# A change to a kernel

A Trainium2 kernel in raw Bass for eight cores. Each change is traced through the code before it is run; then its result is given, and at the end why.

## The inputs

From the reference program:

~~~python
D_MODEL = 2048
BATCH = 8
SEQ = 2048
DEPTH = 1
HEAD_DIM = 64
N_Q_HEADS = D_MODEL // HEAD_DIM
N_KV_HEADS = 4
GQA_GROUP = N_Q_HEADS // N_KV_HEADS
WINDOW = 128
GLA_HEADS = 4
GLA_DK = (D_MODEL // 2) // GLA_HEADS
GLA_DV = D_MODEL // GLA_HEADS
GLA_GATE_RANK = 16
GLA_GATE_NORMALIZER = 16.0
GLA_CHUNK = 64
FFN_HIDDEN = ((8 * D_MODEL // 3 + 255) // 256) * 256
RMS_EPS = 1e-6
MASK_VALUE = -1e30
IN_WIDTHS = (
    N_Q_HEADS * HEAD_DIM,
    N_KV_HEADS * HEAD_DIM,
    N_KV_HEADS * HEAD_DIM,
    GLA_HEADS * GLA_DK,
    GLA_HEADS * GLA_DK,
    GLA_HEADS * GLA_DV,
    GLA_GATE_RANK,
    GLA_HEADS * GLA_DV,
    D_MODEL,
    D_MODEL,
)
D_IN = sum(IN_WIDTHS)
kernel_name = "hybrid_swa_sink_gla_swiglu_block"
def setup_inputs(seed: int = 0) -> dict:
    key = jax.random.key(seed)
    ks = jax.random.split(key, 14)
    f32 = jnp.float32
    def normal(k, shape, scale):
        return jax.random.normal(k, shape, f32) * scale
    return {
        "x": jax.random.normal(ks[0], (BATCH, SEQ, D_MODEL), f32),
        "norm1_w": 1.0 + normal(ks[1], (DEPTH, D_MODEL), 0.02),
        "w_in": normal(ks[2], (DEPTH, D_MODEL, D_IN), D_MODEL ** -0.5),
        "gla_gate_w2": normal(ks[3], (DEPTH, GLA_GATE_RANK, GLA_HEADS * GLA_DK), GLA_GATE_RANK ** -0.5),
        "gla_gate_b": normal(ks[4], (DEPTH, GLA_HEADS * GLA_DK), 0.02),
        "attn_sinks": normal(ks[5], (DEPTH, N_Q_HEADS), 0.5),
        "gla_norm_w": 1.0 + normal(ks[6], (DEPTH, GLA_DV), 0.02),
        "w_out": normal(ks[7], (DEPTH, D_MODEL, D_MODEL), D_MODEL ** -0.5),
        "norm2_w": 1.0 + normal(ks[8], (DEPTH, D_MODEL), 0.02),
        "w_ffn_gate": normal(ks[9], (DEPTH, D_MODEL, FFN_HIDDEN), D_MODEL ** -0.5),
        "w_ffn_up": normal(ks[10], (DEPTH, D_MODEL, FFN_HIDDEN), D_MODEL ** -0.5),
        "w_ffn_down": normal(ks[11], (DEPTH, FFN_HIDDEN, D_MODEL), FFN_HIDDEN ** -0.5),
        "final_norm_w": 1.0 + normal(ks[12], (D_MODEL,), 0.02),
    }
~~~

## The kernel

This version passes the check below. Parts that the changes do not touch are left out, as marked.

~~~python
import numpy as np
import concourse.bass as bass
import concourse.mybir as mybir
from collections import deque
from concourse.bass_utils import run_bass_kernel_spmd
F32 = mybir.dt.float32
BF16 = mybir.dt.bfloat16
AF = mybir.ActivationFunctionType
ALU = mybir.AluOpType
D = 2048
T = 2048
HT = 1024
NTL = HT // 128
KC = D // 128
FF = 5632
HC = FF // 128
DIN = 12816
O_AQ, O_AK, O_AV, O_GQ, O_GK, O_GV, O_GLR, O_GR, O_GA, O_GB = (
    0, 2048, 2304, 2560, 3584, 4608, 6656, 6672, 8720, 10768)
EPS = 1e-6
NEG = -30000.0
KB = 1024
CELL = 256
RING = 4
PIECES = (15, 15, 14)
ENGS = ("pe", "act", "dve", "pool", "sp")
class Op:
    __slots__ = ("eng", "fn", "deps", "chan", "inc", "signal", "count", "is_dma", "seq")
class Sched:
    def __init__(self, nc):
        self.nc = nc
        self.streams = {e: [] for e in ENGS}
        self.last_w = {}
        self.readers = {}
        self.chan_ops = {}
        self.final_waits = []
    def op(self, eng, fn, reads=(), writes=(), dma=False, chan=None):
        o = Op()
        o.eng = eng
        o.fn = fn
        o.is_dma = dma
        o.inc = 16 if dma else 1
        o.chan = ("dma", chan) if dma else eng
        o.signal = bool(dma)
        o.count = None
        best = {}
        def add(d):
            if (not d.is_dma) and (not dma) and d.eng == eng and eng == "pe":
                return
            b = best.get(d.chan)
            if b is None or d.seq > b.seq:
                best[d.chan] = d
        for r in reads:
            w = self.last_w.get(r)
            if w is not None:
                add(w)
            if isinstance(r, tuple) and r[0] == "ps":
                for rd in self.readers.get(r, {}).values():
                    if rd.eng != eng:
                        add(rd)
        for r in writes:
            w = self.last_w.get(r)
            if w is not None:
                add(w)
            for rd in self.readers.get(r, {}).values():
                add(rd)
        o.deps = list(best.values())
        lst = self.chan_ops.setdefault(o.chan, [])
        o.seq = len(lst)
        lst.append(o)
        wset = set(writes)
        for r in wset:
            self.last_w[r] = o
            self.readers[r] = {}
        for r in reads:
            if r not in wset:
                self.readers.setdefault(r, {})[o.chan] = o
        self.streams[eng].append(o)
        return o
    def finalize_on(self, eng, ops):
        self.final_waits.append((eng, list(ops)))
    def emit(self):
# ... lines 83 to 92 left out
        for chan, ops in self.chan_ops.items():
# ... lines 94 to 100 left out
            if any_sig:
                sems[chan] = nc.alloc_semaphore(name="sm%d" % nsem)
                nsem += 1
        finals = {}
        for eng, ops in self.final_waits:
            finals.setdefault(eng, []).extend(ops)
        handles = {"pe": "tensor", "act": "scalar", "dve": "vector", "pool": "gpsimd", "sp": "sync"}
        with nc.Block() as block:
            for e in ENGS:
# ... lines 110 to 113 left out
                def body(engine, stream=stream, fin=fin):
                    known = {}
                    for o in stream:
                        for d in o.deps:
                            if known.get(d.chan, 0) >= d.count:
                                continue
                            engine.wait_ge(sems[d.chan], d.count)
                            known[d.chan] = d.count
                        ins = o.fn(engine)
                        if o.signal:
                            ins.then_inc(sems[o.chan], o.inc)
                    for d in fin:
                        if known.get(d.chan, 0) >= d.count:
                            continue
                        engine.wait_ge(sems[d.chan], d.count)
                        known[d.chan] = d.count
                block_fn = {"pe": block.tensor, "act": block.scalar, "dve": block.vector, "pool": block.gpsimd,
                            "sp": block.sync}[e]
                block_fn(body)
class Buf:
    def __init__(self, nc, name, base, off, shape, dt):
# ... lines 135 to 144 left out
        if len(shape) == 1:
            self.ap = flat
        elif len(shape) == 2:
            self.ap = flat.rearrange("p (a b) -> p a b", a=shape[0])
        else:
            self.ap = flat.rearrange("p (a b c) -> p a b c", a=shape[0], b=shape[1])
        self.end = off + n * self.es
    def k(self, r0=0, r1=None, c0=0, c1=None):
        r1 = self.rows if r1 is None else r1
        c1 = self.w if c1 is None else c1
        out = []
        for r in range(r0, r1):
            b0 = self.off + (r * self.w + c0) * self.es
            b1 = self.off + (r * self.w + c1) * self.es
            out.extend(range(b0 // CELL, (b1 + CELL - 1) // CELL))
        return out
    def f(self, c0, c1):
        b0 = self.off + c0 * self.es
        b1 = self.off + c1 * self.es
        return list(range(b0 // CELL, (b1 + CELL - 1) // CELL))
    @property
    def all(self):
        return self.f(0, self.n)
def build_nc():
    nc = bass.Bass("TRN2", target_bir_lowering=False)
    S = Sched(nc)
    def din(name, shape):
        return nc.dram_tensor(name, list(shape), F32, kind="ExternalInput").ap()
# ... lines 173 to 187 left out
    out = nc.dram_tensor("out", [T, D], F32, kind="ExternalOutput").ap()
    hd = nc.dram_tensor("hd", [T, D], F32, kind="Internal").ap()
    w2d = nc.dram_tensor("w2d", [96, 1024], BF16, kind="Internal").ap()
    sd = nc.dram_tensor("sd", [4, 128, 1024], F32, kind="Internal").ap()
# ... lines 192 to 196 left out
    TOTAL = 212736
    base = (nc.sbuf_base + 63) // 64 * 64
    cur = [0]
    seen = {}
    def alloc(name, shape, dt, at=None):
        seen[name] = seen.get(name, 0) + 1
        nm = "%s%d" % (name, seen[name])
        if at is None:
            at = cur[0]
            b = Buf(nc, nm, base, at, shape, dt)
            cur[0] = (b.end + CELL - 1) // CELL * CELL
        else:
            b = Buf(nc, nm, base, at, shape, dt)
        assert b.end <= TOTAL, (shape, at, b.end)
        return b
    identb = alloc("identb", [128], BF16)
    nw = alloc("nw", [2, KC], F32, at=256)
    sink = alloc("sink", [32], F32, at=384)
# ... lines 215 to 225 left out
    wsl = [alloc("wsl", [KC, 512], BF16) for _ in range(RING)]
    X = alloc("X", [KC, HT], BF16)
    mT = alloc("mT", [KC, HT], BF16)
    M0 = cur[0]
    MSZ = TOTAL - M0
    assert MSZ >= 75 * KB + 512, MSZ
    ffT = alloc("ffT", [HC, HT], BF16, at=mT.off)
    yX = alloc("yX", [4, D], F32, at=X.off)
    W0 = M0 + 56 * KB
    assert ffT.end <= W0
    c = M0
    kT = [alloc("kT", [HT], BF16, at=M0 + o_ * KB) for o_ in (44, 46, 36, 38)]
    vT = alloc("vT", [NTL, 256], BF16, at=c + 8 * KB)
    a_sel = alloc("a_sel", [8, 128], F32, at=c + 12 * KB)
    a_P = [alloc("a_P", [8, 128], BF16, at=c + (16 + 2 * j) * KB) for j in range(2)]
    a_q = [alloc("a_q", [4, 512], BF16, at=M0 + 40 * KB), alloc("a_q", [4, 512], BF16, at=c + 20 * KB)]
    a_sg = [alloc("a_sg", [4, 512], BF16, at=c + 32 * KB), alloc("a_sg", [4, 512], BF16, at=c + 24 * KB)]
    a_tmp = [alloc("a_tmp", [512], F32, at=c + (28 + 2 * j) * KB) for j in range(2)]
    a_pc = alloc("a_pc", [8, 128], BF16, at=c)
    a_pp = alloc("a_pp", [8, 128], BF16, at=c + 2 * KB)
    a_sm = [alloc("a_sm", [2, 8], F32, at=c + 4 * KB + 256 * j) for j in range(4)]
    a_sd = [alloc("a_sd", [5, 8], F32, at=c + 5 * KB + 256 * j) for j in range(4)]
    nsink = alloc("nsink", [32], F32, at=c + 6 * KB)
    Sst = [alloc("Sst", [2, 512], F32, at=c + 4 * KB * j) for j in range(2)]
    Sbf = [alloc("Sbf", [2, 512], BF16, at=c + 8 * KB + 2 * KB * j) for j in range(2)]
    g_v = [alloc("g_v", [512], BF16, at=c + (12 + j) * KB) for j in range(4)]
    g_rs = [alloc("g_rs", [512], BF16, at=c + (16 + j) * KB) for j in range(4)]
    g_tmp = [alloc("g_tmp", [512], F32, at=c + (20 + 2 * j) * KB) for j in range(2)]
    g_S2 = [alloc("g_S2", [512], F32, at=c + (24 + 2 * j) * KB) for j in range(2)]
    g_G = [alloc("g_G", [512], BF16, at=c + (28 + j) * KB) for j in range(2)]
    g_ktok = [alloc("g_ktok", [256], BF16, at=c + 30 * KB + 512 * j) for j in range(2)]
    g_attm = [alloc("g_attm", [128], BF16, at=c + 31 * KB + 256 * j) for j in range(2)]
    g_sc = [alloc("g_sc", [3, 2, 8], F32, at=M0 + 75 * KB + 256 * j) for j in range(2)]
    qd = alloc("qd", [2, HT], BF16, at=M0 + 40 * KB)
    ki = alloc("ki", [2, HT], BF16, at=M0 + 44 * KB)
    eg = alloc("eg", [2, 512], F32, at=M0 + 48 * KB)
    ei = alloc("ei", [2, 512], F32, at=M0 + 52 * KB)
    gm_ = alloc("gm_", [2, 512], F32, at=M0 + 56 * KB)
    gl_ = alloc("gl_", [2, 512], F32, at=M0 + 60 * KB)
    w2S = alloc("w2S", [HT], BF16, at=M0 + 64 * KB)
    glrS = alloc("glrS", [HT], BF16, at=M0 + 66 * KB)
    gst = [alloc("gst", [96], BF16, at=M0 + 68 * KB + 256 * j) for j in range(2)]
    gr = [alloc("gr", [2, 64], F32, at=M0 + 69 * KB + 512 * j) for j in range(2)]
    wt = [alloc("wt", [HT], F32, at=M0 + 48 * KB + 4 * KB * j) for j in range(2)]
    wp = [alloc("wp", [HT], BF16, at=M0 + 56 * KB + 2 * KB * j) for j in range(3)]
    gnws = alloc("gnws", [512], F32, at=M0 + 72 * KB)
    scanm = alloc("scanm", [512], BF16, at=M0 + 74 * KB)
    hboff = [48, 52, 32, 36, 40, 44, 24, 28]
    hb = [alloc("hb", [D], BF16, at=M0 + o_ * KB) for o_ in hboff]
    hsl = [alloc("hsl", [512], F32, at=W0 + 3 * KB + 2 * KB * j) for j in range(4)]
    hw = [alloc("hw", [512], F32, at=W0 + 3 * KB + 2 * KB * j) for j in range(8)]
    silu = [alloc("silu", [512], BF16, at=W0 + KB * j) for j in range(3)]
    xnr = [alloc("xnr", [D], BF16, at=W0 + 11 * KB + 4 * KB * j) for j in range(2)]
    fnw_sb = alloc("fnw_sb", [D], F32, at=W0 + 11 * KB)
    xn0 = [alloc("xn0", [D], BF16, at=M0 + 4 * KB * j) for j in range(9)]
    ps = [nc.alloc_psum_tensor("ps%d" % i, [128, 512], F32) for i in range(3)]
    psS = nc.alloc_psum_tensor("psS", [128, 4, 512], F32)
    ps += [psS[:, i, :] for i in range(4)]
    ps.append(nc.alloc_psum_tensor("ps7", [128, 512], F32))
    pools = {"m": [0, 1, 2], "s": [3, 4, 5, 6, 7]}
    pix = {"m": 0, "s": 0}
    def bank(p):
        lst = pools[p]
        b = lst[pix[p] % len(lst)]
        pix[p] += 1
        return b
    def trview(b):
        return ps[b][:, 0:256].bitcast(BF16).rearrange("p (a b) -> p a b", a=4)
    stc = [0]
    def scol():
        j = stc[0] % 64
        stc[0] += 1
        return stat.ap[:, j:j + 1], [("st", j)]
    wlist = []
    WQ = {"issued": 0, "used": 0}
    def wkeys(slot, part, nparts):
        return [("w", slot, q) for q in range(4) if q % nparts == part]
    def issue_load():
        i = WQ["issued"]
        if i >= len(wlist):
            return
        slot = i % RING
        parts = wlist[i]
        for p, (dst_fn, src) in enumerate(parts):
            S.op("pool", (lambda e, dst_fn=dst_fn, src=src, slot=slot: e.dma_start(out=dst_fn(wsl[slot].ap), in_=src)),
                 writes=wkeys(slot, p, len(parts)), dma=True, chan=("w", slot, p))
        WQ["issued"] = i + 1
    def take():
        i = WQ["used"]
        WQ["used"] = i + 1
        return i % RING
    def full(w_, src, c0, n=512):
        return [((lambda d, n=n: d[:, :, 0:n]), src[:, :, c0:c0 + n])]
    def wres(slot):
        return [("w", slot, q) for q in range(4)]
    def mm(mms, reads, writes):
        def fn(e):
            ins = None
            for (o_, l_, r_, s0, s1) in mms:
                ins = e.matmul(o_, lhsT=l_, rhs=r_, start=s0, stop=s1)
            return ins
        return S.op("pe", fn, reads=reads, writes=writes)
    def act(out_ap, in_ap, func, reads, writes, **kw):
        S.op("act", lambda e: e.activation(out=out_ap, in_=in_ap, func=func, **kw), reads=reads, writes=writes)
    def tt(eng, out_ap, a, b, op, reads, writes):
        S.op(eng, lambda e: e.tensor_tensor(out=out_ap, in0=a, in1=b, op=op), reads=reads, writes=writes)
    def stt(out_ap, a, sc, b, op0, op1, reads, writes):
        S.op("dve", lambda e: e.scalar_tensor_tensor(out=out_ap, in0=a, scalar=sc, in1=b, op0=op0, op1=op1),
             reads=reads, writes=writes)
    def ts(eng, out_ap, a, s1, s2, op0, op1, reads, writes):
        if s2 is None:
            S.op(eng, lambda e: e.tensor_scalar(out=out_ap, in0=a, scalar1=s1, scalar2=None, op0=op0), reads=reads,
                 writes=writes)
        else:
            S.op(eng, lambda e: e.tensor_scalar(out=out_ap, in0=a, scalar1=s1, scalar2=s2, op0=op0, op1=op1),
                 reads=reads, writes=writes)
    def copy(eng, out_ap, in_ap, reads, writes):
        if eng == "act":
            S.op("act", lambda e: e.copy(out=out_ap, in_=in_ap), reads=reads, writes=writes)
        else:
            S.op(eng, lambda e: e.tensor_copy(out=out_ap, in_=in_ap), reads=reads, writes=writes)
    def memset(eng, ap, v, writes):
        S.op(eng, lambda e: e.memset(ap, v), writes=writes)
    def spdma(out_ap, in_ap, reads, writes, chan):
        return S.op("sp", lambda e: e.dma_start(out=out_ap, in_=in_ap), reads=reads, writes=writes, dma=True, chan=chan)
    def rstd_pool(ss_ap, ss_k, n, f=1.0):
        t_ap, t_k = scol()
        ts("pool", t_ap, ss_ap, f / n, f * EPS, ALU.mult, ALU.add, ss_k, t_k)
        r_ap, r_k = scol()
        tt("pool", r_ap, t_ap, pconst.ap[:, 0:1], ALU.pow, t_k + ["pconst"], r_k)
        return r_ap, r_k
    chain_q = deque()
    side_q = deque()
    def step(q):
        while q:
            try:
                next(q[0])
                return
            except StopIteration:
                q.popleft()
    par = []
    def tick():
        step(chain_q)
        step(side_q)
        for gen in list(par):
            try:
                next(gen)
            except StopIteration:
                par.remove(gen)
    def drain_par():
        while par:
            for gen in list(par):
                try:
                    next(gen)
                except StopIteration:
                    par.remove(gen)
    def spaced(gen):
        for _ in gen:
            yield
            yield
    def sleep(n):
        for _ in range(n):
            yield
    def drain(q):
        while q:
            for _ in q.popleft():
                pass
    cst_tmp = alloc("cst_tmp", [4, 128], F32, at=W0)
    S.op("sp", lambda e: e.dma_start(out=nw.ap[:, 0, :], in_=n1), writes=["nw"], dma=True, chan="c0")
    S.op("sp", lambda e: e.dma_start(out=cst_tmp.ap, in_=cst), writes=cst_tmp.all, dma=True, chan="c2")
    S.op("sp", lambda e: e.dma_start(out=nw.ap[:, 1, :], in_=n2), writes=["nw2"], dma=True, chan="c1")
    S.op("sp", lambda e: e.dma_start(out=sink.ap, in_=sink_l), writes=["sink"], dma=True, chan="c3")
    copy("dve", identb.ap, cst_tmp.ap[:, 0, :], cst_tmp.all, ["identb"])
    copy("dve", tri.ap, cst_tmp.ap[:, 1, :], cst_tmp.all, ["tri"])
    copy("dve", trip.ap, cst_tmp.ap[:, 2, :], cst_tmp.all, ["trip"])
    copy("dve", triq.ap, cst_tmp.ap[:, 3, :], cst_tmp.all, ["triq"])
    memset("dve", pconst.ap[:, 0:1], -0.5, ["pconst"])
    S.op("sp", lambda e: e.dma_start(out=gbias.ap, in_=gb_d), writes=["gbias"], dma=True, chan="c4")
    S.op("sp", lambda e: e.dma_start(out=w2m.ap, in_=w2m_d), writes=["w2m"], dma=True, chan="c5")
    for half in range(2):
        wlist.append([((lambda d: d[:, :, 0:256]), w_in_v[:, :, O_AV:O_AV + 256]),
# ... lines 407 to 427 left out
    def xk(t):
        return X.k(0, KC, t * 128, (t + 1) * 128)
    XTB = [sum([xk(t) for t in range(tb * 4, tb * 4 + 4)], []) for tb in range(2)]
    def transposes(src, src_k, t, nwi, qs=(0, 1, 2, 3)):
        for q in qs:
            b = bank("s")
            tv = trview(b)
            def tr(e, q=q, tv=tv):
                ins = None
                for j in range(4):
                    k = q * 4 + j
                    ins = e.transpose(out=tv[:, j, :], in_=src[:, k * 128:(k + 1) * 128], identity=identb.ap)
                return ins
# ... lines 441 to 444 left out
    def norm1_load(half, t, buf):
        r0 = half * HT + t * 128
        S.op("pool", lambda e: e.dma_start(out=buf.ap, in_=x[r0:r0 + 128, :]), writes=buf.all, dma=True,
             chan=("xn", buf.off))
    def norm1_tile(half, t, buf):
        ss, ssk = scol()
        S.op("act", lambda e: e.activation(out=X.ap[:, :, t * 128:(t + 1) * 128],
                                           in_=buf.ap.rearrange("p (a b) -> p a b", a=KC), func=AF.Square,
                                           accum_out=ss), reads=buf.all, writes=xk(t) + ssk)
        r, rk = rstd_pool(ss, ssk, D)
        yield
        ts("dve", buf.ap, buf.ap, r, None, ALU.mult, None, buf.all + rk, buf.all)
        yield
        transposes(buf.ap, buf.all, t, 0)
        yield
    def grp_feat(slot, c0, m, tb, evac):
        b = bank("m")
        mm([(ps[b][0:m, :], wsl[slot].ap[:, k, c0:c0 + m], X.ap[:, k, tb * 512:(tb + 1) * 512], k == 0, k == KC - 1)
            for k in range(KC)], wres(slot) + XTB[tb], [("ps", b)])
        evac(b)
    def grp_tok(slot, c0, n, t, evac):
        b = bank("m")
        mm([(ps[b][:, 0:n], X.ap[:, k, t * 128:(t + 1) * 128], wsl[slot].ap[:, k, c0:c0 + n], k == 0, k == KC - 1)
            for k in range(KC)], wres(slot) + xk(t), [("ps", b)])
        evac(b)
    def glr_tr(t):
        yield
        b = bank("s")
        st_ = gst[t % 2]
        S.op("pe", lambda e: e.transpose(out=trview(b)[0:96, 0, :], in_=st_.ap, identity=identb.ap),
             reads=st_.all + ["identb"], writes=[("ps", b)])
        copy("act", glrS.ap[0:96, t * 128:(t + 1) * 128], trview(b)[0:96, 0, :], [("ps", b)],
             glrS.f(t * 128, (t + 1) * 128))
        yield
# ... lines 479 to 498 left out
    def kv_stage(half, tb, vslot, slot):
        for t in range(tb * 4, tb * 4 + 4):
            def evv(b, t=t):
# ... lines 502 to 509 left out
                tt("dve", r_.ap[:, 1, 0:16], r_.ap[:, 0, 0:16], st_.ap[:, 48:64], ALU.subtract, r_.all + st_.all,
                   r_.all)
                copy("dve", st_.ap[:, 80:96], r_.ap[:, 1, 0:16], r_.all, st_.all)
                par.append(glr_tr(t))
            grp_tok(vslot, 0, 272, t, evv)
            tick()
        for kp in range(2):
            def evk(b, kp=kp):
                for a in range(2):
                    for dst in range(2):
                        kk = kp * 2 + a
                        copy("act" if dst else "dve",
                             kT[kk].ap[dst * 64:dst * 64 + 64, tb * 512:(tb + 1) * 512],
                             ps[b][a * 64:a * 64 + 64, :], [("ps", b)], kT[kk].f(tb * 512, (tb + 1) * 512))
            grp_feat(slot, kp * 128, 128, tb, evk)
            tick()
    def proj_unit(u, slots, half):
        kvh, tb = u
        st_ = (kvh * 2 + tb) % 2
        aq, asg = a_q[st_], a_sg[st_]
        for pr in range(4):
            def evq(b, pr=pr):
                copy("act", aq.ap[:, pr, :], ps[b][:, :], [("ps", b)], aq.k(pr, pr + 1))
            grp_feat(slots[0], pr * 128, 128, tb, evq)
            if pr == 3 and tb == 1:
                issue_load()
            tick()
        for pr in range(4):
            def evg(b, pr=pr):
                tmp = a_tmp[pr % 2]
                act(tmp.ap, ps[b][:, :], AF.Tanh, [("ps", b)], tmp.all, scale=0.5)
                ts("pool", asg.ap[:, pr, :], tmp.ap, 0.5, 0.5, ALU.mult, ALU.add, tmp.all, asg.k(pr, pr + 1))
            grp_feat(slots[1], pr * 128, 128, tb, evg)
            if pr == 3 and tb == 1:
# ... lines 544 to 547 left out
    def vap(kvh, gblk):
        if gblk < 0:
            return vprev.ap[:, kvh, :], vprev.all
        return vT.ap[:, gblk, kvh * 64:(kvh + 1) * 64], vT.k(gblk, gblk + 1)
    SB = [("ps", 3 + i) for i in range(4)]
    sview = psS[:, :, :].rearrange("p b (c k) -> p (b c) k", c=2)
    def att_blocks(half):
        blocks = [(kvh, tb, n) for kvh in range(4) for tb in range(2) for n in range(4)]
        def scores(i):
# ... lines 557 to 562 left out
            for pr in range(4):
                for hf in range(2):
# ... lines 565 to 568 left out
                    if gb > 0:
                        l.append((o[:, c0:c0 + 256], q, kT[kvh].ap[hs, (gb - 1) * 128:(gb + 1) * 128], True, True))
                    else:
                        if not first:
                            l.append((o[:, c0:c0 + 128], q, kprev.ap[hs, kvh, :], True, True))
                        l.append((o[:, c0 + 128:c0 + 256], q, kT[kvh].ap[hs, 0:128], True, True))
            if gb > 0:
                rd += kT[kvh].f((gb - 1) * 128, (gb + 1) * 128)
            else:
                rd += kT[kvh].f(0, 128) + kprev.all
            mm(l, rd, SB)
            if first:
                S.op("act", lambda e: e.activation(out=a_sel.ap, in_=sview[:, :, 128:256], func=AF.Copy, scale=0.0,
# ... lines 582 to 592 left out
            sd_ = a_sd[i % 4]
            tt("dve", sd_.ap[:, 0, :], sink.ap[:, kvh * 8:(kvh + 1) * 8], sm.ap[:, 1, :], ALU.add, ["sink"] + sm.all,
               sd_.all)
        def exps(i):
            sm, sd_ = a_sm[i % 4], a_sd[i % 4]
            P = a_P[i % 2]
            for h in range(8):
                act(P.ap[:, h, :], a_sel.ap[:, h, :], AF.Exp, a_sel.k(h, h + 1) + sm.all, P.k(h, h + 1), scale=0.125,
                    bias=sm.ap[:, 1, h:h + 1])
            act(sd_.ap[:, 1, :], sd_.ap[:, 0, :], AF.Exp, sd_.all, sd_.all)
        def sums(i):
            sd_, P = a_sd[i % 4], a_P[i % 2]
            S.op("dve", lambda e: e.tensor_reduce(out=sd_.ap[:, 2, :], in_=P.ap, axis=mybir.AxisListType.X,
                                                  op=ALU.add), reads=P.all, writes=sd_.all)
            tt("dve", sd_.ap[:, 3, :], sd_.ap[:, 2, :], sd_.ap[:, 1, :], ALU.add, sd_.all, sd_.all)
            S.op("dve", lambda e: e.reciprocal(out=sd_.ap[:, 4, :], in_=sd_.ap[:, 3, :]), reads=sd_.all,
                 writes=sd_.all)
            tt("pool", P.ap, P.ap, sd_.ap[:, 4, :].unsqueeze(2).to_broadcast([128, 8, 128]), ALU.mult, P.all + sd_.all,
               P.all)
        tp = ps[7][:, :].bitcast(BF16).rearrange("p (a b) -> p a b", a=8)
        def trans(i):
            kvh, tb, n = blocks[i]
            P = a_P[i % 2]
            def tr(e):
                ins = None
                for h in range(8):
                    ins = e.transpose(out=tp[:, h, :], in_=P.ap[:, h, :], identity=identb.ap)
                return ins
            S.op("pe", tr, reads=P.all + ["identb"], writes=[("ps", 7)])
            tt("dve", a_pc.ap, tp, tri.ap.unsqueeze(1).to_broadcast([128, 8, 128]), ALU.mult, [("ps", 7), "tri"],
               a_pc.all)
            if half * NTL + tb * 4 + n > 0:
                tt("dve", a_pp.ap, tp, trip.ap.unsqueeze(1).to_broadcast([128, 8, 128]), ALU.mult,
                   [("ps", 7), "trip"], a_pp.all)
        def pv(i):
            kvh, tb, n = blocks[i]
            gb = tb * 4 + n
            kbs = ([(gb - 1, a_pp)] if half * NTL + gb > 0 else []) + [(gb, a_pc)]
            l, rd = [], []
            for j, (blk, pt) in enumerate(kbs):
                va, vk = vap(kvh, blk)
                rd += vk + pt.all
                for hf in range(2):
                    l.append((ps[7][hf * 64:hf * 64 + 64, :], va, pt.ap[:, hf * 4:hf * 4 + 4, :], j == 0,
                              j == len(kbs) - 1))
            mm(l, rd, [("ps", 7)])
            t_ = gb * 128
            asg = a_sg[tb]
            tt("dve", mT.ap[:, kvh * 4:(kvh + 1) * 4, t_:t_ + 128], ps[7][:, :].rearrange("p (a b) -> p a b", a=4),
               asg.ap[:, :, n * 128:(n + 1) * 128], ALU.mult, [("ps", 7)] + asg.k(0, 4, n * 128, (n + 1) * 128),
               mT.k(kvh * 4, kvh * 4 + 4, t_, t_ + 128))
        N = len(blocks)
        for i in range(N + 2):
            if 0 <= i - 2:
                trans(i - 2)
            if 0 <= i - 1 < N:
                sums(i - 1)
            if i < N:
                scores(i)
            yield
            if i < N:
                exps(i)
            if 0 <= i - 2:
                pv(i - 2)
            yield
    gbank = ["s"]
    def gates_pre(h, tb):
        for dk in range(2):
            b = bank(gbank[0])
            mm([(ps[b][:, :], w2S.ap[0:96, h * 256 + dk * 128:h * 256 + (dk + 1) * 128],
                 glrS.ap[0:96, tb * 512:(tb + 1) * 512], True, True)], w2S.all + glrS.f(tb * 512, (tb + 1) * 512),
               [("ps", b)])
            bc = gbias.ap[:, h * 2 + dk:h * 2 + dk + 1]
            ts("dve", gm_.ap[:, dk, :], ps[b][:, :], bc, 0.0, ALU.add, ALU.min, [("ps", b), "gbias"],
               gm_.k(dk, dk + 1))
            act(gl_.ap[:, dk, :], ps[b][:, :], AF.Abs, [("ps", b), "gbias"], gl_.k(dk, dk + 1), bias=bc)
            yield
        act(gl_.flat, gl_.flat, AF.Exp, gl_.all, gl_.all, scale=-1.0)
        act(gl_.flat, gl_.flat, AF.Ln, gl_.all, gl_.all, bias=1.0)
        yield
        tt("dve", gm_.flat, gm_.flat, gl_.flat, ALU.subtract, gm_.all + gl_.all, gm_.all)
        for dk in range(2):
            S.op("dve", lambda e, dk=dk: e.tensor_tensor_scan(out=gl_.ap[:, dk, :], data0=scanm.ap,
                                                              data1=gm_.ap[:, dk, :], initial=0.0, op0=ALU.mult,
                                                              op1=ALU.add),
                 reads=scanm.all + gm_.k(dk, dk + 1), writes=gl_.k(dk, dk + 1))
        yield
        gv = gl_.flat.rearrange("p (a b) -> p a b", a=8)
        mid = gv[:, :, 63:64].to_broadcast([128, 8, 128])
        tt("dve", gm_.flat.rearrange("p (a b) -> p a b", a=8), gv, mid, ALU.subtract, gl_.all, gm_.all)
        yield
    def gates_fin(h, tb):
        sc = g_sc[h % 2]
        act(eg.flat, gm_.flat, AF.Exp, gm_.all, eg.all, scale=1.0 / 16)
        act(ei.flat, gm_.flat, AF.Exp, gm_.all, ei.all, scale=-1.0 / 16)
        for j, (src, col) in enumerate(((gl_, 127), (gm_, 127), (gl_, 63))):
            v = src.flat.rearrange("p (a b c) -> p a b c", a=2, b=4)[:, :, :, col]
            act(sc.ap[:, j, :, tb * 4:(tb + 1) * 4], v, AF.Exp, src.all, [("gsc", h % 2, j, tb)], scale=1.0 / 16)
    def gates_side(h):
        for _ in gates_pre(h, 0):
            yield
        gates_fin(h, 0)
        yield
        for _ in gates_pre(h, 1):
            yield
    def s_init(half, h):
        st_ = Sst[h % 2]
        if half == 0:
            memset("pool", st_.flat, 0.0, st_.all)
        else:
            spdma(st_.flat, sd[h], [("sd", h)], st_.all, ("sl", h % 2))
    def chain_pair(half, h, t0):
        st_, sb_ = Sst[h % 2], Sbf[h % 2]
        sc = g_sc[h % 2]
        def c1(t):
            tb = t // 4
            cs = slice(t * 128, (t + 1) * 128)
            qk = qd.k(0, 2, t * 128, (t + 1) * 128)
            kk = ki.k(0, 2, t * 128, (t + 1) * 128)
            if half * NTL + t > 0:
                for dk in range(2):
                    act(sb_.ap[:, dk, :], st_.ap[:, dk, :], AF.Copy, st_.k(dk, dk + 1) + [("gsc", h % 2, 2, tb)],
                        sb_.k(dk, dk + 1), scale=sc.ap[:, 2, dk, t:t + 1])
            for dk in range(2):
                s2 = g_S2[dk]
                ts("pool", s2.ap, st_.ap[:, dk, :], sc.ap[:, 0, dk, t:t + 1], None, ALU.mult, None,
                   st_.k(dk, dk + 1) + [("gsc", h % 2, 0, tb)], s2.all)
            b = bank("s")
            mm([(ps[b][:, 0:128], ki.ap[:, dk, cs], qd.ap[:, dk, cs], dk == 0, dk == 1) for dk in range(2)], qk + kk,
               [("ps", b)])
            am = g_attm[t % 2]
            tt("dve", am.ap, ps[b][:, 0:128], tri.ap, ALU.mult, [("ps", b), "tri"], am.all)
            b2 = bank("s")
            tv = trview(b2)
            def tr(e):
                ins = None
                for dk in range(2):
                    ins = e.transpose(out=tv[:, dk, :], in_=ki.ap[:, dk, cs], identity=identb.ap)
                return ins
            S.op("pe", tr, reads=kk + ["identb"], writes=[("ps", b2)])
            kt = g_ktok[t % 2]
            copy("act", kt.ap, tv[:, 0:2, :].rearrange("p a b -> p (a b)"), [("ps", b2)], kt.all)
        def c2(t):
            tb = t // 4
            cs = slice(t * 128, (t + 1) * 128)
            am, kt, v = g_attm[t % 2], g_ktok[t % 2], g_v[t % 4]
            bo = bank("s")
            first = half * NTL + t == 0
            l = [(ps[bo][:, :], am.ap, v.ap, True, first)]
            rd = am.all + v.all
            if not first:
                for dk in range(2):
                    l.append((ps[bo][:, :], qd.ap[:, dk, cs], sb_.ap[:, dk, :], False, dk == 1))
                rd = rd + qd.k(0, 2, t * 128, (t + 1) * 128) + sb_.all
            mm(l, rd, [("ps", bo)])
            G = g_G[t % 2]
            ss, ssk = scol()
            S.op("act", lambda e: e.activation(out=G.ap, in_=ps[bo][:, :], func=AF.Square, accum_out=ss),
                 reads=[("ps", bo)], writes=G.all + ssk)
            r, rk = rstd_pool(ss, ssk, 512, 16.0)
            bus = []
            for dk in range(2):
                bu = bank("s")
                bus.append(bu)
                mm([(ps[bu][:, :], kt.ap[:, dk * 128:(dk + 1) * 128], v.ap, True, True)], kt.all + v.all, [("ps", bu)])
                s2 = g_S2[dk]
                stt(st_.ap[:, dk, :], ps[bu][:, :], sc.ap[:, 1, dk, t:t + 1], s2.ap, ALU.mult, ALU.add,
                    [("ps", bu), ("gsc", h % 2, 1, tb)] + s2.all, st_.k(dk, dk + 1))
            rs = g_rs[t % 4]
            stt(G.ap, ps[bo][:, :], r, rs.ap, ALU.mult, ALU.mult, [("ps", bo)] + rk + rs.all, G.all)
        def c3(t):
            G = g_G[t % 2]
            b = bank("s")
            tv = trview(b)
            def tr(e):
                ins = None
                for j in range(4):
                    ins = e.transpose(out=tv[:, j, :], in_=G.ap[:, j * 128:(j + 1) * 128], identity=identb.ap)
                return ins
            S.op("pe", tr, reads=G.all + ["identb"], writes=[("ps", b)])
            mk_ = mT.k(h * 4, h * 4 + 4, t * 128, (t + 1) * 128)
            mv = mT.ap[:, h * 4:(h + 1) * 4, t * 128:(t + 1) * 128]
            tt("dve", mv, tv, mv, ALU.add, [("ps", b)] + mk_, mk_)
        a, b_ = t0, t0 + 1
        c1(a)
        yield
        c2(a)
        yield
        c1(b_)
        yield
        c2(b_)
        yield
        c3(a)
        yield
        c3(b_)
        if t0 == NTL - 2 and half == 0 and h < 3:
            spdma(sd[h], st_.flat, st_.all, [("sd", h)], ("ss", h % 2))
        yield
    def gla_head(half, h):
        slot = take()
        for tb in range(2):
            for dk in range(2):
                def evq(b, dk=dk, tb=tb):
                    stt(qd.ap[:, dk, tb * 512:(tb + 1) * 512], ps[b][:, :], 1.0 / 16, eg.ap[:, dk, :], ALU.mult,
                        ALU.mult, [("ps", b)] + eg.k(dk, dk + 1), qd.k(dk, dk + 1, tb * 512, (tb + 1) * 512))
                grp_feat(slot, dk * 128, 128, tb, evq)
                tick()
            for dk in range(2):
                def evk(b, dk=dk, tb=tb):
                    tt("dve", ki.ap[:, dk, tb * 512:(tb + 1) * 512], ps[b][:, :], ei.ap[:, dk, :], ALU.mult,
                       [("ps", b)] + ei.k(dk, dk + 1), ki.k(dk, dk + 1, tb * 512, (tb + 1) * 512))
                grp_feat(slot, 256 + dk * 128, 128, tb, evk)
                if tb == 1 and dk == 1:
                    issue_load()
                tick()
            if tb == 0:
                gates_fin(h, 1)
        def settle():
            drain(chain_q)
            gbank[0] = "s"
            if h == 0 and half == 0:
                copy("pool", vprev.ap, vT.ap[:, NTL - 1, :].rearrange("p (a b) -> p a b", a=4), vT.k(NTL - 1, NTL),
                     vprev.all)
            if h + 1 < 4:
                side_q.append(gates_side(h + 1))
            s_init(half, h)
        if h > 0:
            settle()
        sv, sr, sb2 = take(), take(), take()
        for p in range(4):
            if p > 0:
                chain_q.append(chain_pair(half, h, 2 * p - 2))
            for t in (2 * p, 2 * p + 1):
                def evv(b, t=t):
                    copy("act", g_v[t % 4].ap, ps[b][:, :], [("ps", b)], g_v[t % 4].all)
                grp_tok(sv, 0, 512, t, evv)
                if t == NTL - 1:
                    issue_load()
                tick()
                if h == 0 and t == 1:
                    settle()
            for t in (2 * p, 2 * p + 1):
                def evr(b, t=t):
                    tmp = g_tmp[t % 2]
                    rs = g_rs[t % 4]
                    act(tmp.ap, ps[b][:, :], AF.Tanh, [("ps", b)], tmp.all, scale=0.5)
                    stt(rs.ap, tmp.ap, 1.0, ps[b][:, :], ALU.add, ALU.mult, tmp.all + [("ps", b)], rs.all)
                grp_tok(sr, 0, 512, t, evr)
                if t == NTL - 1:
                    issue_load()
                tick()
            for t in (2 * p, 2 * p + 1):
                def evb(b, t=t):
                    tmp = g_tmp[t % 2]
                    rs = g_rs[t % 4]
                    act(tmp.ap, ps[b][:, :], AF.Tanh, [("ps", b)], tmp.all, scale=0.5)
                    stt(rs.ap, tmp.ap, 1.0, rs.ap, ALU.add, ALU.mult, tmp.all + rs.all, rs.all)
                    tt("pool", rs.ap, rs.ap, gnws.ap, ALU.mult, rs.all + gnws.all, rs.all)
                grp_tok(sb2, 0, 512, t, evb)
                if t == NTL - 1:
                    issue_load()
                tick()
            drain(chain_q)
        drain(side_q)
        chain_q.append(chain_pair(half, h, NTL - 2))
    def hview(half, t, g):
        r0 = half * HT + t * 128
        return hd[r0:r0 + 128, g * 512:(g + 1) * 512]
    def norm2_tile(t):
        s_, sk_ = scol()
        S.op("dve", lambda e: e.tensor_reduce(out=s_, in_=ssb.ap[:, t * 4:t * 4 + 4], axis=mybir.AxisListType.X,
                                              op=ALU.add),
             reads=[("ss", t, g) for g in range(4)], writes=sk_)
        r, rk = rstd_pool(s_, sk_, D)
        yield
        ts("dve", hb[t].ap, hb[t].ap, r, None, ALU.mult, None, hb[t].all + rk, hb[t].all)
        yield
        transposes(hb[t].ap, hb[t].all, t, 1, (0, 1))
        yield
        transposes(hb[t].ap, hb[t].all, t, 1, (2, 3))
        yield
    def wout_stage(half):
        seq = [(g, t) for g in range(4) for t in range(NTL)]
        slots = {}
        def xload(i):
            if i >= len(seq):
                return
            g, t = seq[i]
            r0 = half * HT + t * 128
            spdma(hw[i % 8].ap, x[r0:r0 + 128, g * 512:(g + 1) * 512], [], hw[i % 8].all, ("hl", i % 8))
        def hstore(i):
            if i < 0:
                return
            g, t = seq[i]
            spdma(hview(half, t, g), hw[i % 8].ap, hw[i % 8].all, [("h", half, t, g)], ("hs", i % 8))
        for i in range(6):
            xload(i)
        slot = None
        for i, (g, t) in enumerate(seq):
            if t == 0:
                slot = take()
            if g == 0 and t == 6:
                drain(chain_q)
            b = bank("m")
            mm([(ps[b][:, :], mT.ap[:, k, t * 128:(t + 1) * 128], wsl[slot].ap[:, k, :], k == 0, k == KC - 1)
                for k in range(KC)], wres(slot) + mT.k(0, KC, t * 128, (t + 1) * 128), [("ps", b)])
            if t == NTL - 1:
                issue_load()
            if i >= 2:
                xload(i + 4)
            hs = hw[i % 8]
            tt("dve", hs.ap, ps[b][:, :], hs.ap, ALU.add, [("ps", b)] + hs.all, hs.all)
            hstore(i - 1)
            hk = hb[t].f(g * 512, (g + 1) * 512)
            ssc = ssb.ap[:, t * 4 + g:t * 4 + g + 1]
            S.op("act", lambda e, hs=hs, t=t, g=g, ssc=ssc: e.activation(
                out=hb[t].ap[:, g * 512:(g + 1) * 512], in_=hs.ap, func=AF.Square, accum_out=ssc),
                reads=hs.all, writes=hk + [("ss", t, g)])
            copy("act", hb[t].ap[:, g * 512:(g + 1) * 512], hs.ap, hs.all, hk)
            tick()
            if g == 3:
                par.append(norm2_tile(t))
        hstore(len(seq) - 1)
        if half == 0:
            spdma(sd[3], Sst[1].flat, Sst[1].all, [("sd", 3)], ("ss", 1))
    def ffn_gu(half):
        n = [0]
        sls = [take(), take()]
        order = [(j, sub, 0) for j in range(2) for sub in range(2)]
        order += [(j, sub, 1) for j in range(2) for sub in range(2)]
        order += [(j, sub, tb) for j in range(2, HC // 2) for sub in range(2) for tb in range(2)]
        for j, sub, tb in order:
            if (j, sub, tb) == (0, 0, 1):
                drain_par()
            if (j, sub, tb) == (2, 0, 0) and half == 1:
                load_fnw()
                for t in range(NTL):
                    side_q.append(final_tile(t))
            if (sub, tb) == (0, 0) and j >= 2:
                sls.append(take())
            slot = sls[j]
            hc = j * 2 + sub
            bg = bank("m")
            mm([(ps[bg][:, :], wsl[slot].ap[:, k, sub * 128:(sub + 1) * 128],
                 X.ap[:, k, tb * 512:(tb + 1) * 512], k == 0, k == KC - 1) for k in range(KC)],
               wres(slot) + XTB[tb], [("ps", bg)])
# ... lines 939 to 941 left out
            tick()
            bu = bank("m")
            mm([(ps[bu][:, :], wsl[slot].ap[:, k, 256 + sub * 128:256 + (sub + 1) * 128],
                 X.ap[:, k, tb * 512:(tb + 1) * 512], k == 0, k == KC - 1) for k in range(KC)],
               wres(slot) + XTB[tb], [("ps", bu)])
            tt("dve", ffT.ap[:, hc, tb * 512:(tb + 1) * 512], ps[bu][:, :], sl.ap, ALU.mult,
               [("ps", bu)] + sl.all, ffT.k(hc, hc + 1, tb * 512, (tb + 1) * 512))
            if (sub, tb) == (1, 1):
                issue_load()
            tick()
    out_dmas = []
    def final_rstd(half, t):
        s_, sk_ = scol()
        S.op("dve", lambda e: e.tensor_reduce(out=s_, in_=ssb.ap[:, 32 + t * 4:32 + t * 4 + 4],
                                              axis=mybir.AxisListType.X, op=ALU.add),
             reads=[("ssy", t, g) for g in range(4)], writes=sk_)
        return rstd_pool(s_, sk_, D)
    def final_stt(dst, dk_, r, rk, g):
        stt(dst, dst, r, fnw_sb.ap[:, g * 512:(g + 1) * 512], ALU.mult, ALU.mult,
            dk_ + rk + fnw_sb.f(g * 512, (g + 1) * 512), dk_)
    def final_store(half, t, g, src, sk_, chan):
        r0 = half * HT + t * 128
        out_dmas.append(spdma(out[r0:r0 + 128, g * 512:(g + 1) * 512], src, sk_, [("out", half, t, g)], chan))
    def final_tile(t):
        r, rk = final_rstd(0, t)
# ... lines 967 to 978 left out
    def tail_loads(t):
        for g in range(3):
            q = (3 * t + g) % 8
            spdma(tail_ring[q].ap, hview(1, t, g), [("h", 1, t, g)], tail_ring[q].all, ("tl", q))
    def tail_final(t, hslot):
        r, rk = final_rstd(1, t)
        yield
        for g in range(4):
            if t >= 4:
                src, sk_ = yX.ap[:, t - 4, g * 512:(g + 1) * 512], yX.k(t - 4, t - 3, g * 512, (g + 1) * 512)
                ch = ("yo", t, g)
            elif g == 3:
                src, sk_, ch = hsl[hslot].ap, hsl[hslot].all, ("hs", hslot)
            else:
# ... lines 993 to 999 left out
    def load_fnw():
        spdma(fnw_sb.ap, fnw, [], fnw_sb.all, "fnw")
    def down_evac(half, t, g, b, j):
# ... lines 1003 to 1007 left out
        else:
            dst, dk_ = hs.ap, hs.all
        tt("dve", dst, ps[b][:, :], hs.ap, ALU.add, [("ps", b)] + hs.all, dk_)
        jk = silu[t % 3]
        ssc = ssb.ap[:, 32 + t * 4 + g:32 + t * 4 + g + 1]
# ... lines 1013 to 1016 left out
    def norm1_one(t):
# ... lines 1018 to 1026 left out
        for _ in sleep(2):
            yield
        ts("dve", buf.ap, buf.ap, r, None, ALU.mult, None, buf.all + rk, buf.all)
        for _ in sleep(2):
            yield
# ... lines 1032 to 1034 left out
    def norm1_col(t0):
        for _ in sleep(8 * t0):
            yield
        for t in range(t0, NTL, 2):
            for _ in norm1_one(t):
                yield
    def down_stage(half):
        pools["m"], pools["s"] = [0, 1, 2, 3, 4], [5, 6, 7]
        seq = [(g, t) for g in range(4) for t in range(NTL)]
        def hload(i):
            if i < len(seq):
                g, t = seq[i]
                spdma(hsl[i % 4].ap, hview(half, t, g), [("h", half, t, g)], hsl[i % 4].all, ("hl", i % 4))
# ... lines 1048 to 1051 left out
        def part(p, t, b, slot):
            np_, k0 = PIECES[p], offs[p]
            mm([(ps[b][:, :], ffT.ap[:, k0 + q, t * 128:(t + 1) * 128], wsl[slot].ap[:, q, :],
                 (p == 0 and q == 0), (p == np3 - 1 and q == np_ - 1)) for q in range(np_)],
               wres(slot) + ffT.k(k0, k0 + np_, t * 128, (t + 1) * 128), [("ps", b)])
# ... lines 1057 to 1111 left out
            def n1b():
                for t in range(4, 8):
                    for _ in norm1_tile(0, t, xn0[t]):
                        yield
# ... lines 1116 to 1150 left out
def _consts():
    j = np.arange(128)[:, None]
    i = np.arange(128)[None, :]
    cst = np.zeros((128, 4, 128), np.float32)
    cst[:, 0, :] = np.eye(128, dtype=np.float32)
    cst[:, 1, :] = np.where(j <= i, 1.0, 0.0)
    cst[:, 2, :] = np.where(j > i, 1.0, 0.0)
    cst[:, 3, :] = np.where(i <= j, 1.0, 0.0)
    return cst
def _w2m():
    m = np.zeros((128, 4), np.float32)
    for blk, piece in enumerate((0, 1, 2, 0, 1, 0)):
        m[blk * 16:(blk + 1) * 16, piece] = 1.0
    return m
def _col_layout(v):
    return np.ascontiguousarray(np.asarray(v, np.float32).reshape(KC, 128).T)
def make_in_maps(inputs, ncores=8):
# ... lines 1168 to 1173 left out
    shared = {
# ... lines 1175 to 1184 left out
        "w2r": np.ascontiguousarray(np.tile(f(inputs["gla_gate_w2"])[0], (6, 1))),
# ... lines 1186 to 1195 left out
def kernel(**inputs):
    nc = build_nc()
    in_maps = make_in_maps(inputs, 8)
    res = run_bass_kernel_spmd(nc, in_maps, core_ids=list(range(8)))
    return np.stack([np.asarray(r["out"], dtype=np.float32) for r in res.results], axis=0)
~~~

## The check

Each version is built for the chip and then run in the instruction-level simulator with its race detector on. The run must end, and the outputs must be finite and agree with the reference within bounds. A version can fail by a data race, a semaphore race, a deadlock, NaN or inf, wrong values, a read of memory that it has not written, or a refusal by the build. The simulator fills memory that was never written with NaN and refuses most reads of bytes that still belong to an earlier tile.

## Change 1, to the kernel above

~~~diff
--- before.py
+++ after.py
@@ -253,7 +253,7 @@
     g_tmp = [alloc("g_tmp", [512], F32, at=c + (20 + 2 * j) * KB) for j in range(2)]
     g_S2 = [alloc("g_S2", [512], F32, at=c + (24 + 2 * j) * KB) for j in range(2)]
     g_G = [alloc("g_G", [512], BF16, at=c + (28 + j) * KB) for j in range(2)]
-    g_ktok = [alloc("g_ktok", [256], BF16, at=c + 30 * KB + 512 * j) for j in range(2)]
+    g_ktok = alloc("g_ktok", [NTL, 256], BF16, at=c + 68 * KB)
     g_attm = [alloc("g_attm", [128], BF16, at=c + 31 * KB + 256 * j) for j in range(2)]
     g_sc = [alloc("g_sc", [3, 2, 8], F32, at=M0 + 75 * KB + 256 * j) for j in range(2)]
     qd = alloc("qd", [2, HT], BF16, at=M0 + 40 * KB)
@@ -656,6 +656,13 @@
                 pv(i - 2)
             yield
     gbank = ["s"]
+    late = []
+    def flush():
+        while late:
+            late.pop(0)()
+    def xbar(out_ap, in_ap, reads, writes, chan):
+        S.op("sp", lambda e: e.dma_start_transpose(out=out_ap, in_=in_ap), reads=reads, writes=writes, dma=True,
+             chan=("xb",) + chan)
     def gates_pre(h, tb):
         for dk in range(2):
             b = bank(gbank[0])
@@ -722,20 +729,10 @@
                [("ps", b)])
             am = g_attm[t % 2]
             tt("dve", am.ap, ps[b][:, 0:128], tri.ap, ALU.mult, [("ps", b), "tri"], am.all)
-            b2 = bank("s")
-            tv = trview(b2)
-            def tr(e):
-                ins = None
-                for dk in range(2):
-                    ins = e.transpose(out=tv[:, dk, :], in_=ki.ap[:, dk, cs], identity=identb.ap)
-                return ins
-            S.op("pe", tr, reads=kk + ["identb"], writes=[("ps", b2)])
-            kt = g_ktok[t % 2]
-            copy("act", kt.ap, tv[:, 0:2, :].rearrange("p a b -> p (a b)"), [("ps", b2)], kt.all)
         def c2(t):
             tb = t // 4
             cs = slice(t * 128, (t + 1) * 128)
-            am, kt, v = g_attm[t % 2], g_ktok[t % 2], g_v[t % 4]
+            am, v = g_attm[t % 2], g_v[t % 4]
             bo = bank("s")
             first = half * NTL + t == 0
             l = [(ps[bo][:, :], am.ap, v.ap, True, first)]
@@ -754,27 +751,22 @@
             for dk in range(2):
                 bu = bank("s")
                 bus.append(bu)
-                mm([(ps[bu][:, :], kt.ap[:, dk * 128:(dk + 1) * 128], v.ap, True, True)], kt.all + v.all, [("ps", bu)])
+                mm([(ps[bu][:, :], g_ktok.ap[:, t, dk * 128:(dk + 1) * 128], v.ap, True, True)],
+                   g_ktok.k(t, t + 1, dk * 128, (dk + 1) * 128) + v.all, [("ps", bu)])
                 s2 = g_S2[dk]
                 stt(st_.ap[:, dk, :], ps[bu][:, :], sc.ap[:, 1, dk, t:t + 1], s2.ap, ALU.mult, ALU.add,
                     [("ps", bu), ("gsc", h % 2, 1, tb)] + s2.all, st_.k(dk, dk + 1))
             rs = g_rs[t % 4]
             stt(G.ap, ps[bo][:, :], r, rs.ap, ALU.mult, ALU.mult, [("ps", bo)] + rk + rs.all, G.all)
+            xbar(rs.ap.rearrange("p (a b) -> p a b", a=4), G.ap, G.all, rs.all, ("G", t % 4))
         def c3(t):
-            G = g_G[t % 2]
-            b = bank("s")
-            tv = trview(b)
-            def tr(e):
-                ins = None
-                for j in range(4):
-                    ins = e.transpose(out=tv[:, j, :], in_=G.ap[:, j * 128:(j + 1) * 128], identity=identb.ap)
-                return ins
-            S.op("pe", tr, reads=G.all + ["identb"], writes=[("ps", b)])
+            gt = g_rs[t % 4]
             mk_ = mT.k(h * 4, h * 4 + 4, t * 128, (t + 1) * 128)
             mv = mT.ap[:, h * 4:(h + 1) * 4, t * 128:(t + 1) * 128]
-            tt("dve", mv, tv, mv, ALU.add, [("ps", b)] + mk_, mk_)
+            tt("dve", mv, gt.ap.rearrange("p (a b) -> p a b", a=4), mv, ALU.add, gt.all + mk_, mk_)
         a, b_ = t0, t0 + 1
         c1(a)
+        flush()
         yield
         c2(a)
         yield
@@ -784,7 +776,7 @@
         yield
         c3(a)
         yield
-        c3(b_)
+        late.append(lambda: c3(b_))
         if t0 == NTL - 2 and half == 0 and h < 3:
             spdma(sd[h], st_.flat, st_.all, [("sd", h)], ("ss", h % 2))
         yield
@@ -802,6 +794,9 @@
                     tt("dve", ki.ap[:, dk, tb * 512:(tb + 1) * 512], ps[b][:, :], ei.ap[:, dk, :], ALU.mult,
                        [("ps", b)] + ei.k(dk, dk + 1), ki.k(dk, dk + 1, tb * 512, (tb + 1) * 512))
                 grp_feat(slot, 256 + dk * 128, 128, tb, evk)
+                xbar(g_ktok.ap[:, tb * 4:tb * 4 + 4, dk * 128:(dk + 1) * 128], ki.ap[:, dk, tb * 512:(tb + 1) * 512],
+                     ki.k(dk, dk + 1, tb * 512, (tb + 1) * 512),
+                     g_ktok.k(tb * 4, tb * 4 + 4, dk * 128, (dk + 1) * 128), ("k", tb, dk))
                 if tb == 1 and dk == 1:
                     issue_load()
                 tick()
@@ -893,13 +888,14 @@
                 slot = take()
             if g == 0 and t == 6:
                 drain(chain_q)
+                flush()
             b = bank("m")
             mm([(ps[b][:, :], mT.ap[:, k, t * 128:(t + 1) * 128], wsl[slot].ap[:, k, :], k == 0, k == KC - 1)
                 for k in range(KC)], wres(slot) + mT.k(0, KC, t * 128, (t + 1) * 128), [("ps", b)])
             if t == NTL - 1:
                 issue_load()
-            if i >= 2:
-                xload(i + 4)
+            if i >= 3:
+                xload(i + 3)
             hs = hw[i % 8]
             tt("dve", hs.ap, ps[b][:, :], hs.ap, ALU.add, [("ps", b)] + hs.all, hs.all)
             hstore(i - 1)
~~~

### Trace

1. Hunks in order.
 - `g_ktok`: two 512-byte tiles at c+30 KB become one [8,256] BF16 tile at c+68 KB.
 - `late`, `flush` and `xbar` are new. `xbar` is an SP transposing DMA on channels `("xb",...)`.
 - c1 loses the PE transpose of `ki`, its "s" bank and the act copy.
 - c2 reads `g_ktok` row t, then transposes G into `g_rs[t%4]` by DMA.
 - c3 loses its PE transpose and adds `g_rs[t%4]` into mT. c3 of the odd block goes to `late`.
 - gla_head adds four `ki` to `g_ktok` transposes per head.
 - wout_stage adds a `flush()` at t == 6, and moves `xload(i + 4)` from `i >= 2` to `xload(i + 3)` from `i >= 3`.

2. Footprint of the new tile. 8 x 256 x 2 = 4096 bytes, so M0+68 KB to M0+72 KB. Row t starts at 68 KB + 512t: row 6 at 71 KB, row 7 at 71.5 KB. `gnws` starts at 72 KB and is not touched. `gst` (68 KB) and `gr` (69 KB) lie inside, but serve kv_stage and `glr_tr`. `hw[j]` lies at 56+3+2j KB: hw[4] 67-69, hw[5] 69-71, hw[6] 71-73. Keys are 256-byte cells of the offset, so aliases get dependencies, but only in the order of the op calls. A write called before a read makes the read wait for it and see the new bytes. Each alias therefore needs its call order checked.

3. Are the `xbar` operands legal? Source and destination are BF16 in SBUF, 128 partitions, issued from SP. The Trainium skill's page on DMA allows transposes from SP or ACT, 2-byte dtypes, an SBUF destination and 32-byte alignment. Offsets are multiples of 256 over a base rounded to 64. That page also warns of two transposing streams in flight together; all of these issue from SP, one stream. The block order of `dma_start_transpose` with a [128,4,128] output over a [128,512] input is not shown. The intended reading is out[p,a,b] = in[b,a*128+p], which matches both uses.

4. Is `g_ktok` written before it is read? For tb=0 and 1, dk=0 and 1, `xbar(...)` follows `grp_feat(..., evk)`, whose evac writes the same `ki` cells. Its read list carries `ki.k(dk, dk + 1, ...)`, so it waits for DVE. c2's matmul reads `g_ktok.k(t, t + 1, dk * 128, ...)`, exactly one cell, last written by that DMA. The wait on the full 16 is generated.

5. Can the next head overwrite rows 6 and 7 too early? `chain_pair(half,h,6)` is appended at the end of head h. Head h+1 ticks four times in tb=0: c1(6), c2(6), c1(7), c2(7). The tb=0 transposes write only rows 0-3. Those for tb=1 write rows 4-7 and are called after tick 4, so c2(7) is ahead of them. Closed by the four ticks.

6. `g_rs` lifetime. c2(t) reads rs, then `xbar` writes rs after the stt wrote G. The G read is recorded, so the Square that reuses `g_G[t%2]` waits for the DMA. c3(1) sits in `late`. With p=2, the first tick after the t=4 value group runs c1(2) and flushes c3(1), before evr(5) rewrites rs[1]. Across heads, c3(7) of head h is flushed by c1(0) of head h+1, on the t=2 value tick at p=1, before evr(3) touches rs[3]. Each deferred lambda closes over its own h and b_. Nothing is lost here.

7. Channel reuse. `("xb","G",t%4)` is next used at t+4. Between them c3(t) waits on the DMA, evr waits on c3, and c2(t+4) follows evr. `("k",tb,dk)` recurs one head later, behind the matmuls that waited on it. Two increments of one channel are not in flight together. Eight more semaphores are added. All waits point to earlier-called ops, so no cycle arises.

8. wout's mT readers. The matmul at i reads mT columns of t. c3(5) of head 3 is flushed in tick 0, before i=5. c3(6) runs in tick 4 and `late.append` in tick 5; at i=6 `drain(chain_q)` and `flush()` place c3(7) before the t=6 and t=7 matmuls. hb[4] (40 KB, over `qd`) is first written at i=4, after c2(7) in tick 3. Good.

9. Is the moved xload safe against `g_ktok`? Chain queue at wout entry: gla_head(3) ends with `chain_q.append(chain_pair(half, h, NTL - 2))` and has no tick after it. The queue was emptied by `drain(chain_q)` just before.
 - Before the loop: xload(0..5). hw[4] and hw[5] cover rows 0-5, all consumed.
 - i=0: tick runs c1(6). i=1: tick runs c2(6), reads row 6. i=2: tick runs c1(7).
 - i=3: `if i >= 3: xload(i + 3)` calls xload(6), writing hw[6] = 71-73 KB. It precedes `tick()` in the body.
 - i=3, tick: c2(7) reads `g_ktok` row 7 at 71.5-72 KB.
 So row 7 is overwritten before its reader is called. The reader's `last_w` is the x load, so it waits for it: ordered, no race, wrong bytes. The old `g_ktok` at 30 KB did not meet hw[6]. The driver between gla_head(3) and wout_stage is left out; a tick there would shift c2(7) ahead of xload(6), but none is printed.

10. Following the value. In half 0, row 7 holds F32 words x[768:896, 128:256], read as BF16. The high halves are ordinary numbers. The low halves are mantissa bits with an arbitrary exponent field; about one in 256 has all ones. 128 partitions x 128 low halves = 16384 patterns, so about 64 are NaN or inf, and others reach 1e38. The matmul `g_ktok.ap[:, t, ...]` by v carries them into ps[bu], and the stt into Sst[1]. `spdma(sd[3], Sst[1].flat, ...)` stores that, and half 1's s_init for h=3 loads it. `sb_` then feeds the output matmul of t=8 onward, then mT, w_out and the output. In half 1 the same overwrite harms only an unused final state.

11. Remaining places. Removing c1's transposes drops an "s" bank use and an act copy; the PE-to-ACT wait went with them and is replaced by the DMA wait. `kk` still guards the score matmul. c3's tensor_tensor has both inputs in SBUF at partition 0, so the start quadrants agree.

12. Weighing. The transposes, the deferral and the channels hold on the printed lines. The certain fault on the printed call order is xload(6) over row 7 one tick before c2(7) in half 0. It is fully ordered, so the race detector has no cause to stop it. Its bytes decode partly as NaN and inf and enter the carried state. The forecast is non-finite values; the doubt is an unseen tick in the driver.

Verdict before the run: it produces NaN or inf (chance of passing: 24 in 100).

### Result

The version read memory that it had not written, or went out of bounds.

~~~text
RuntimeError: Attempt to read data for sbuf tensor g_ktok1_107 (id: 70) accessed memory that's potentially conflicting with
  - hw7_149 (line 143, 
~~~

## Trying a fix

Step 9 of the trace found this fault. In the message, cut after line 143, `g_ktok1_107` is `g_ktok`; `hw7_149` is `hw[6]`, since `alloc` counts names from one. The read is c2(7)'s. Calling `xload` after `tick()` puts xload(6) behind it.

~~~diff
--- before.py
+++ after.py
@@ -895,6 +895,4 @@
             if t == NTL - 1:
                 issue_load()
-            if i >= 3:
-                xload(i + 3)
             hs = hw[i % 8]
             tt("dve", hs.ap, ps[b][:, :], hs.ap, ALU.add, [("ps", b)] + hs.all, hs.all)
@@ -907,4 +905,6 @@
             copy("act", hb[t].ap[:, g * 512:(g + 1) * 512], hs.ap, hs.all, hk)
             tick()
+            if i >= 3:
+                xload(i + 3)
             if g == 3:
                 par.append(norm2_tile(t))
~~~

At i=3 the tick calls c2(7), so xload(6) then waits for its matmuls. Loads still run three tiles ahead, and the ring slot's old store, tile i-5, was called earlier; every wait points backwards. No space or semaphore is added. The remaining risk is what the early stop hid: the block order of the crossbar output, the values, or a clash in the left-out driver or the second half. Chance of passing: 80 in 100.

The patched version passed the check.

The run confirms call order and values under the simulator; on a chip the patched version was not run. The patch cures the fault: load 6 waits for the row's last reader. It gives up some prefetch lead: loads 7 to 31 needed no move for this fault, yet are now called after `hstore(i - 1)` and the tick, on the same SP queue. No other printed place needs the move.

## Why change 1 failed

The deciding rule is the check's: most reads of bytes that now belong to another tile are refused, and this matmul's is one of them. The key tracking orders calls but does not choose between them, so a reader called after the load is made to wait for it and would get x bytes.

Before the change `g_ktok` stood at c+30 KB, clear of `hw`; of the tiles that `wout_stage` writes, only `hb[7]` at M0+28 KB covered it, first written at i=7. By the code a chip would be harmed: half 0's head 3 state goes through `sd[3]` into half 1 (not run).

The trace in hindsight. Cause right, manifestation wrong. Step 9 decided it, and the message names exactly its pair of tiles. False is step 12, "The forecast is non-finite values": the simulator refuses the read itself, as the check states, so no NaN is reached. Step 10's estimate of about 64 NaN or inf patterns recounts correctly (16384/256) but describes what would follow, not the run. Step 9 rested on a left-out driver between gla_head(3) and wout_stage; the message fits no tick there. The patched version keeps the transposes and the deferral, so the block order left open in step 3 holds in the simulator; it settles nothing about the chip.

To carry over. When a tile moves to an address shared with a prefetch ring, count generator ticks against the ring's load calls, including whether the load precedes `tick()` in the trip. If the check refuses reads of another tile's bytes, forecast that refusal before any numeric effect.
